# Start-up of the first projection chunk: halved load, split and product for the first two weight pieces, and a shorter tensor warm-up

A Trainium2 kernel in raw Bass, reviewed for correctness before it was run.

## The reference

~~~python
import math
import jax, jax.numpy as jnp
from jax import lax
import numpy as np
D_MODEL = 2048
BATCH = 1
SEQ = 256
DEPTH = 1
CHUNK = 64
HEAD_DIM = 64
T5_HEADS = 16
A_HEADS = T5_HEADS
A_KV_HEADS = 2
A_WINDOW_CHUNKS = 2
A_WIDTH = A_HEADS * HEAD_DIM
B_HEADS = T5_HEADS
B_WIDTH = B_HEADS * HEAD_DIM
B_LATENT = 256
IDX_HEADS = 8
IDX_DIM = 64
TOPK_MAX = 256
B_QBLOCK = 128
C_HEADS = 16
C_WIDTH = C_HEADS * HEAD_DIM
C_PREV_CHUNKS = 8
C_REL_MAX = 256
C_REL_SIZE = CHUNK + C_REL_MAX
T5_PAST_BUCKETS = 24
T5_FUT_BUCKETS = 8
T5_BUCKETS = T5_PAST_BUCKETS + T5_FUT_BUCKETS
T5_PAST_EXACT = 12
T5_FUT_EXACT = 4
T5_MAX_DIST = 128
RMS_EPS = 1e-6
NEG = -1e30
PROJ_SIZES = (
    A_WIDTH, A_KV_HEADS * HEAD_DIM, A_KV_HEADS * HEAD_DIM, A_WIDTH,
    B_WIDTH, B_LATENT, IDX_HEADS * IDX_DIM, IDX_DIM, IDX_HEADS, B_WIDTH,
    C_WIDTH, C_WIDTH, C_WIDTH, C_WIDTH,
    D_MODEL, D_MODEL, D_MODEL,
)
PROJ_COLS = sum(PROJ_SIZES)
kernel_name = "hybrid_chunk_causal_swa_dsa_chunkattn"
def _rmsnorm(x, g):
    xf = x.astype(jnp.float32)
    y = xf * lax.rsqrt(jnp.mean(xf * xf, axis=-1, keepdims=True) + RMS_EPS)
    return (y * g.astype(jnp.float32)).astype(x.dtype)
def _split_cols(p):
    offs = np.cumsum(PROJ_SIZES)[:-1].tolist()
    return jnp.split(p, offs, axis=-1)
def _log_bucket(d, n, exact, max_dist):
    d = jnp.maximum(d, 0)
    df = jnp.maximum(d, 1).astype(jnp.float32)
    large = exact + (jnp.log(df / exact) / math.log(max_dist / exact) * (n - exact)).astype(jnp.int32)
    return jnp.where(d < exact, d, jnp.minimum(large, n - 1))
def _t5_bucket(rel):
    past = _log_bucket(-rel, T5_PAST_BUCKETS, T5_PAST_EXACT, T5_MAX_DIST)
    fut = T5_PAST_BUCKETS + _log_bucket(rel - 1, T5_FUT_BUCKETS, T5_FUT_EXACT, CHUNK)
    return jnp.where(rel > 0, fut, past)
def _band_chunks(t):
    parts = []
    for j in range(A_WINDOW_CHUNKS - 1, 0, -1):
        parts.append(jnp.pad(t[:, :-j], ((0, 0), (j, 0)) + ((0, 0),) * (t.ndim - 2)))
    parts.append(t)
    return jnp.concatenate(parts, axis=2)
def _mixer_a(q, k, v, sink, t5_bias):
    b, s = q.shape[:2]
    nc = s // CHUNK
    grp = A_HEADS // A_KV_HEADS
    w = A_WINDOW_CHUNKS * CHUNK
    q = q.reshape(b, nc, CHUNK, A_KV_HEADS, grp, HEAD_DIM)
    kb = _band_chunks(k.reshape(b, nc, CHUNK, A_KV_HEADS, HEAD_DIM))
    vb = _band_chunks(v.reshape(b, nc, CHUNK, A_KV_HEADS, HEAD_DIM))
    logits = jnp.einsum("bnqgrd,bnkgd->bngrqk", q, kb).astype(jnp.float32) * HEAD_DIM ** -0.5
    qi = jnp.arange(CHUNK, dtype=jnp.int32)
    key_off = jnp.arange(w, dtype=jnp.int32) - (A_WINDOW_CHUNKS - 1) * CHUNK
    rel = key_off[None, :] - qi[:, None]
    bias = t5_bias[:, _t5_bucket(rel)].astype(jnp.float32).reshape(A_KV_HEADS, grp, CHUNK, w)
    valid = (jnp.arange(nc, dtype=jnp.int32)[:, None] * CHUNK + key_off[None, :]) >= 0
    logits = jnp.where(valid[None, :, None, None, None, :], logits + bias, NEG)
    sink_l = sink.astype(jnp.float32).reshape(A_KV_HEADS, grp)[None, None, :, :, None, None]
    m = jnp.maximum(jnp.max(logits, axis=-1, keepdims=True), sink_l)
    p = jnp.exp(logits - m)
    probs = p / (jnp.sum(p, axis=-1, keepdims=True) + jnp.exp(sink_l - m))
    out = jnp.einsum("bngrqk,bnkgd->bnqgrd", probs.astype(vb.dtype), vb)
    return out.reshape(b, s, A_WIDTH)
def _mixer_b(q, ckv, iq, ik, iw, w_uk, w_uv, t5_bias):
    b, s = q.shape[:2]
    nb = s // B_QBLOCK
    k_sel = min(TOPK_MAX, s // 4)
    qs = q.reshape(b, nb, B_QBLOCK, B_HEADS, HEAD_DIM).swapaxes(0, 1)
    iqs = iq.reshape(b, nb, B_QBLOCK, IDX_HEADS, IDX_DIM).swapaxes(0, 1)
    iws = iw.reshape(b, nb, B_QBLOCK, IDX_HEADS).swapaxes(0, 1)
    tpos = jnp.arange(s, dtype=jnp.int32).reshape(nb, B_QBLOCK)
    key_chunk = jnp.arange(s, dtype=jnp.int32) // CHUNK
    def block(args):
        qb, iqb, iwb, tb = args
        rel_h = jax.nn.relu(jnp.einsum("bqhd,bsd->bqhs", iqb, ik).astype(jnp.float32) * IDX_DIM ** -0.5)
        score = jnp.einsum("bqh,bqhs->bqs", iwb.astype(jnp.float32), rel_h) * IDX_HEADS ** -0.5
        adm = key_chunk[None, :] <= (tb // CHUNK)[:, None]
        score = jnp.where(adm[None], score, NEG)
        _, idx = lax.top_k(score, k_sel)
        c_sel = jax.vmap(lambda c, i: c[i])(ckv, idx)
        q_lat = jnp.einsum("bqhd,hdc->bqhc", qb, w_uk)
        logits = jnp.einsum("bqhc,bqkc->bhqk", q_lat, c_sel).astype(jnp.float32) * HEAD_DIM ** -0.5
        rel = idx - tb[None, :, None]
        bias = jnp.moveaxis(jnp.take(t5_bias, _t5_bucket(rel), axis=1), 0, 1).astype(jnp.float32)
        valid = (idx // CHUNK) <= (tb // CHUNK)[None, :, None]
        logits = jnp.where(valid[:, None], logits + bias, NEG)
        p = jax.nn.softmax(logits, axis=-1).astype(c_sel.dtype)
        o_lat = jnp.einsum("bhqk,bqkc->bqhc", p, c_sel)
        return jnp.einsum("bqhc,hcd->bqhd", o_lat, w_uv)
    out = lax.map(block, (qs, iqs, iws, tpos))
    return out.swapaxes(0, 1).reshape(b, s, B_WIDTH)
def _mixer_c(q, k, v, rel_table):
    b, s = q.shape[:2]
    nc = s // CHUNK
    pad = C_PREV_CHUNKS * CHUNK
    band = pad + CHUNK
    q = q.reshape(b, s, C_HEADS, HEAD_DIM)
    k_pad = jnp.pad(k.reshape(b, s, C_HEADS, HEAD_DIM), ((0, 0), (pad, 0), (0, 0), (0, 0)))
    v_pad = jnp.pad(v.reshape(b, s, C_HEADS, HEAD_DIM), ((0, 0), (pad, 0), (0, 0), (0, 0)))
    qi = jnp.arange(CHUNK, dtype=jnp.int32)
    ki = jnp.arange(band, dtype=jnp.int32)
    dist = pad + qi[:, None] - ki[None, :]
    bias = rel_table[:, jnp.clip(dist, -(CHUNK - 1), C_REL_MAX) + CHUNK - 1].astype(jnp.float32)
    def chunk(n):
        qn = lax.dynamic_slice_in_dim(q, n * CHUNK, CHUNK, axis=1)
        kn = lax.dynamic_slice_in_dim(k_pad, n * CHUNK, band, axis=1)
        vn = lax.dynamic_slice_in_dim(v_pad, n * CHUNK, band, axis=1)
        logits = jnp.einsum("bqhd,bkhd->bhqk", qn, kn).astype(jnp.float32) * HEAD_DIM ** -0.5 + bias
        valid = n * CHUNK - pad + ki >= 0
        logits = jnp.where(valid, logits, NEG)
        p = jax.nn.softmax(logits, axis=-1).astype(vn.dtype)
        return jnp.einsum("bhqk,bkhd->bqhd", p, vn)
    out = lax.map(chunk, jnp.arange(nc, dtype=jnp.int32))
    return jnp.moveaxis(out, 0, 1).reshape(b, s, C_WIDTH)
def setup_inputs(seed: int = 0) -> dict:
    key = jax.random.key(seed)
    ks = jax.random.split(key, 14)
    f32 = jnp.float32
    nrm = lambda k, shape, scale: jax.random.normal(k, shape, f32) * scale
    return {
        "x": nrm(ks[0], (BATCH, SEQ, D_MODEL), 1.0),
        "ln_g": 1.0 + nrm(ks[1], (DEPTH, D_MODEL), 0.02),
        "w_in": nrm(ks[2], (DEPTH, D_MODEL, PROJ_COLS), D_MODEL ** -0.5),
        "ckv_g": 1.0 + nrm(ks[3], (DEPTH, B_LATENT), 0.02),
        "w_uk": nrm(ks[4], (DEPTH, B_HEADS, HEAD_DIM, B_LATENT), B_LATENT ** -0.5),
        "w_uv": nrm(ks[5], (DEPTH, B_HEADS, B_LATENT, HEAD_DIM), B_LATENT ** -0.5),
        "sink": nrm(ks[6], (DEPTH, A_HEADS), 0.5),
        "c_rel_bias": nrm(ks[7], (DEPTH, C_HEADS, C_REL_SIZE), 0.2),
        "t5_bias": nrm(ks[8], (T5_HEADS, T5_BUCKETS), 0.2),
        "w_pa": nrm(ks[9], (DEPTH, A_WIDTH, D_MODEL), A_WIDTH ** -0.5),
        "w_pb": nrm(ks[10], (DEPTH, B_WIDTH, D_MODEL), B_WIDTH ** -0.5),
        "w_pc": nrm(ks[11], (DEPTH, C_WIDTH, D_MODEL), C_WIDTH ** -0.5),
        "w_o": nrm(ks[12], (DEPTH, D_MODEL, D_MODEL), D_MODEL ** -0.5),
        "final_g": 1.0 + nrm(ks[13], (D_MODEL,), 0.02),
    }
def reference(x, ln_g, w_in, ckv_g, w_uk, w_uv, sink, c_rel_bias, t5_bias, w_pa, w_pb, w_pc, w_o, final_g):
    for l in range(DEPTH):
        h = _rmsnorm(x, ln_g[l])
        (qa, ka, va, za, qb, ckv, iq, ik, iw, zb, qc, kc, vc, zc, ga, gb, gc) = _split_cols(h @ w_in[l])
        ckv = _rmsnorm(ckv, ckv_g[l])
        ya = _mixer_a(qa, ka, va, sink[l], t5_bias) * jax.nn.silu(za)
        yb = _mixer_b(qb, ckv, iq, ik, iw, w_uk[l], w_uv[l], t5_bias) * jax.nn.silu(zb)
        yc = _mixer_c(qc, kc, vc, c_rel_bias[l]) * jax.nn.silu(zc)
        merged = (jax.nn.sigmoid(ga) * (ya @ w_pa[l])
                  + jax.nn.sigmoid(gb) * (yb @ w_pb[l])
                  + jax.nn.sigmoid(gc) * (yc @ w_pc[l]))
        x = x + merged @ w_o[l]
    return _rmsnorm(x, final_g)
_drawn_inputs = setup_inputs
def setup_inputs(seed=0):
    import zlib
    import numpy as np
    out = dict(_drawn_inputs(seed))
    spreads = {}
    factors = {'ln_g': 5.729,
     'ckv_g': 8.0,
     'sink': 8.0,
     'c_rel_bias': 6.318,
     't5_bias': 4.189,
     'final_g': 2.779}
    for name, (base, spread) in spreads.items():
        noise = np.random.default_rng([zlib.crc32(name.encode()), seed]).standard_normal(out[name].shape)
        drawn = base * np.exp(spread * noise) if base else spread * noise
        out[name] = __import__('jax').numpy.asarray(drawn.astype(out[name].dtype))
    for name, factor in factors.items():
        out[name] = (out[name] * factor).astype(out[name].dtype)
    return out
~~~

## The kernel before

This version passed the check below.

Parts that the change does not touch are left out, as marked.

~~~python
import math
from contextlib import ExitStack
import numpy as np
import concourse.bass as bass
from concourse import mybir
from concourse.alu_op_type import AluOpType as ALU
F32 = mybir.dt.float32
F32R = mybir.dt.float32r
ACT = mybir.ActivationFunctionType
P = 128
SEQ, D = 256, 2048
NT = SEQ // P
KT = D // P
HD = 64
BW = 1024
LAT = 256
IH = 8
CH = 512
EPS, NEG = 1e-6, -1e30
TAKEN = -3e38
SROW = 3 * P
NPAIR = 24
SIZES = dict(qa=1024, ka=128, va=128, za=1024, qb=1024, ckv=256, iq=512, ik=64, iw=8, zb=1024,
             qc=1024, kc=1024, vc=1024, zc=1024, ga=2048, gb=2048, gc=2048)
COL = dict(zip(SIZES, np.cumsum([0] + list(SIZES.values())[:-1]).tolist()))
def branch(b):
    return [k for n in range(4) for k in (("g", b, n), ("P", b, n))]
def quarters(kind, b):
    return [(kind, b, u) for u in range(4)]
CHUNKS = ([("kvc", 0, 0), ("v", 0, 0), ("v", 0, 1), ("iq", 0, 0), ("ik", 0, 0)] + quarters("q", 0) + quarters("z", 0)
          + [k for u in range(4) for k in (("q", 1, u), ("uk", 0, u))]
          + [("q", 2, 0), ("uv", 0, 0), ("q", 2, 1), ("uv", 0, 1), ("q", 2, 2), ("q", 2, 3)]
          + quarters("k", 0) + quarters("z", 1)
          + branch(0) + quarters("z", 2) + branch(1) + branch(2) + quarters("o", 0))
KINDS = [k for k, _, _ in CHUNKS]
PIECES = [{"uk": 1, "uv": 1, "kvc": 8, "iq": 8, "v": 8, "g": 8, "o": 8}.get(k, 4) for k in KINDS]
FIRST = np.cumsum([0] + PIECES).tolist()
NPIECE = FIRST[-1]
AT = {key: c for c, key in enumerate(CHUNKS)}
END = {key: FIRST[c + 1] for key, c in AT.items()}
COPIED = ("kvc", "v", "uv")
SUMMED = ("q", "k", "uk")
KIND_OF = [k for k, n in zip(KINDS, PIECES) for _ in range(n)]
WIDTHS = dict(ik=288, uk=512)
LEAD = 2
RING = 4
WARM_COLD = 9
HELD = 6
def slots():
    yield -1, FIRST[AT["z", 0, 3]]
    whole = [g for g in range(FIRST[AT["q", 1, 0]], END["k", 0, 3]) if KIND_OF[g] in "qk"]
    for i in range(8):
        yield i, whole[2 + 6 * i]
    for b in range(2):
        yield 8 * b + 8, FIRST[AT["z", b + 1, 0]] + 2
        for k in range(7):
            yield 8 * b + 9 + k, FIRST[AT["g", b, 0]] + 2 + 6 * k
    yield 24, FIRST[AT["g", 2, 0]] + 1
SLOT_G = dict(slots())
SLOT_AT = {g: i for i, g in SLOT_G.items()}
def acts_before(c):
    return sum(k in COPIED for k in KINDS[:c])
def dves_before(c):
    return sum(k in COPIED + SUMMED + ("iq", "ik", "z", "P") for k in KINDS[:c])
def sums_before(c):
    return sum({"iq": 4, "z": 2}.get(k, 2 * (k in SUMMED)) for k in KINDS[:c])
def tanhs_before(c):
    return 2 * sum(k in "zg" for k in KINDS[:c])
def tanhs_z(c):
    return 2 * sum(k == "z" for k in KINDS[:c])
def bucket(rel):
    f = np.float32
    def log_bucket(d, n, exact, most):
# ... lines 74 to 76 left out
        return min(exact + int(x), n - 1)
    return 24 + log_bucket(rel - 1, 8, 4, 64) if rel > 0 else log_bucket(-rel, 24, 12, 128)
def hybrid_trunk(nc, x, x_t, w_s, bias, ckv_g, sink, final_g, out):
    x_v = x[0].rearrange("(t p) n -> p t n", p=P)
    out_v = out[0].rearrange("(t p) n -> p t n", p=P)
    with ExitStack() as ctx:
        def sb(name, shape, dt=F32):
            return ctx.enter_context(nc.sbuf_tensor(name, shape, dt))
        def sem(name):
            return ctx.enter_context(nc.semaphore(name))
        raw = sb("raw", [P, RING, 1024])
        w_hi = sb("w_hi", [P, RING, 1024], F32R)
        w_lo = sb("w_lo", [P, RING, 1024], F32R)
        hT = sb("hT", [P, KT, 2, SEQ], F32R)
        ybuf = sb("ybuf", [P, KT, SEQ], F32R)
        merged = sb("merged", [P, NT * D])
        big = sb("big", [P, 16 + 8 * BW])
# ... lines 94 to 131 left out
        y_hi, y_lo = ybuf[:, 0:8, :], ybuf[:, 8:16, :]
        u_hi = ybuf
        u_lo = h_lo
        ln_gT = big[:, 0:KT]
        blocks = big[:, 16:16 + 8 * BW]
        qT = [merged[:, 0:2 * BW].rearrange("p (m s) -> p m s", m=8),
# ... lines 138 to 155 left out
        fin_g = k_b[:, :, :].rearrange("p m s -> p (m s)")
        def x_cols(kt, n=1):
            return big[:, 16 + SEQ * kt:16 + SEQ * (kt + n)]
        bank = [ctx.enter_context(nc.psum_tensor(f"bank{n}", [P, CH], F32)) for n in range(8)]
# ... lines 160 to 193 left out
        uT_hi = sem("uT_hi")
        uT_lo = sem("uT_lo")
        x_scaled = sem("x_scaled")
        hT_hi = sem("hT_hi")
# ... lines 198 to 242 left out
        def halves(g):
            if g >= NPIECE - 2:
                k = 8 * (g - NPIECE + 2)
                return [ybuf[:, n:n + 4, :].rearrange("p k s -> p (k s)") for n in (k, k + 4)]
            return [w[:, g % RING, 0:width(g)] for w in (w_hi, w_lo)]
        def wait(eng, s, value):
            if value > 0:
# ... lines 250 to 252 left out
        def k_rows(p):
            if p < 8:
                return kT_a[:, p // 4, :]
            return (k_b if p < 16 else kT_c)[:, p % 8, :]
        def v_cols(p, kt, h):
            if p < 8:
                return v_a[:, kt, HD * (p // 4):HD * (p // 4 + 1)]
            n = P * (p % 8) + HD * h
            return (v_b if p < 16 else v_c)[:, kt, n:n + HD]
        def t_of(t):
            return slice(2 * P, 3 * P) if t == 0 else slice(0, 2 * P)
        def two(t):
            return t.rearrange("p (b s) -> p b s", b=2)
        block = ctx.enter_context(nc.Block())
        @block.sync
        def _(sp):
            def load(g):
                s, n = g % RING, width(g)
                wait(sp, lo_ready, g - RING + 1)
                sp.dma_start(raw[:, s, 0:n], w_s[g, :, 0:n]).then_inc(raw_in[s], 16)
            def load_bias(p):
                wait(sp, biased, 4 * (p - 1))
                sp.dma_start(bias_t[:, p % 2, :, :], bias[p].rearrange("p (h n) -> p h n", h=2)
                             ).then_inc(bias_in[p % 2], 16)
            bias_at = {FIRST[AT["q", 0, 2]]: 0, FIRST[AT["q", 0, 3]]: 1}
            for p in range(2, NPAIR):
                bias_at[SLOT_G[p - 3] + 10] = p
            sp.dma_start(raw[:, 0, 0:CH], w_s[0, :, 0:CH]).then_inc(raw_half, 16)
            sp.dma_start(raw[:, 0, CH:2 * CH], w_s[0, :, CH:2 * CH]).then_inc(raw_in[0], 16)
            for j in range(1, 8):
                sp.dma_start(x_cols(2 * j, 2), x_t[:, 16 + 2 * SEQ * j:16 + 2 * SEQ * (j + 1)]).then_inc(xT_in[j], 16)
                load(j)
            sp.dma_start(ckvg, ckv_g.to_broadcast([P, LAT])).then_inc(ckvg_in, 16)
            sp.dma_start(sinks[:, 0:16], sink.to_broadcast([P, 16])).then_inc(sink_in, 16)
            for g in range(8, NPIECE):
                load(g)
                if g in (8, 9):
                    sp.dma_start(x_rows[:, g - 8, :], x_v[:, g - 8, :]).then_inc(x_in[g - 8], 16)
                if g in bias_at:
                    load_bias(bias_at[g])
                if g == FIRST[AT["P", 2, 1]]:
                    sp.wait_ge(yT_lo, 6)
                    sp.dma_start(x_res, x_v).then_inc(res_in, 16)
                    sp.dma_start(fin_g, final_g.rearrange("(a n) -> a n", a=1).to_broadcast([P, D])
                                 ).then_inc(fing_in, 16)
            for t in range(NT):
                for u, s, n in ((2, normed, 1), (0, by_act, 1), (3, normed, 2), (1, by_act, 2)):
                    cols = slice(CH * u, CH * (u + 1))
                    sp.wait_ge(s, 2 * t + n)
                    sp.dma_start(out_v[:, t, cols], x_res[:, t, cols]).then_inc(stored, 16)
            sp.wait_ge(stored, 16 * 8)
        @block.gpsimd
        def _(pool):
            def rms(n, src, width, count):
                pool.wait_ge(ssq_ready, count)
                nc.gpsimd.tensor_scalar(mean_sq[:, n, :], src, 1.0 / width, EPS, ALU.mult, ALU.add
# ... lines 309 to 340 left out
        def _(sc):
            def hi(g):
                if g >= NPIECE:
                    return
                s, n = g % RING, width(g)
                sc.wait_ge(raw_in[s], 16 * (g // RING + 1))
                wait(sc, used, END["P", 2, 3] if g >= NPIECE - 2 else g - RING + 1)
                nc.scalar.activation(halves(g)[0], raw[:, s, 0:n], ACT.Copy).then_inc(hi_ready, 1)
            def attend(g):
                if g - 1 in SLOT_AT:
                    i = SLOT_AT[g - 1]
                    if 0 <= i < NPAIR:
                        sc.wait_ge(pT_ready, 2 * i + 2)
                        wait(sc, pv_ready, i)
                        nc.scalar.activation(probsT[:, 1, :], bank[7][:, 0:SROW], ACT.Copy).then_inc(pT1_copied, 1)
                if g - 3 in SLOT_AT:
                    p = SLOT_AT[g - 3] + 1
                    if p < NPAIR:
# ... lines 359 to 365 left out
                        nc.scalar.activation(sink_exp[:, :, :], sink_arg[:, :, :], ACT.Exp).then_inc(exp_ready, 1)
            def uT_group(j):
                sc.wait_ge(xT_in[j], 16)
                for kt in (2 * j, 2 * j + 1):
                    nc.scalar.activation(u_hi[:, kt, :], x_cols(kt), ACT.Copy, scale=ln_gT[:, kt:kt + 1]
                                         ).then_inc(uT_hi, 1)
            def hT_group(k):
                for kt in range(4 * k, 4 * k + 4):
                    sc.wait_ge(x_scaled, kt + 1)
                    nc.scalar.activation(h_hi[:, kt, :], x_cols(kt), ACT.Copy).then_inc(hT_hi, 1)
            def scaled(dst, src):
                return nc.scalar.activation(dst, src, ACT.Copy, scale=rstd[:, 0, 0:1])
            def carry(c, n, scale=1.0):
                sc.wait_ge(used, FIRST[c + 1])
                nc.scalar.activation(gate[:, n % 2, SEQ:CH] if KINDS[c] != "iq" else gate[:, n // 2, SEQ * (n % 2):SEQ * (n % 2 + 1)],
                                     bank[2 * (c % 2) + n][:, SEQ:CH], ACT.Copy, scale=scale).then_inc(carried, 1)
            def yT_split(b, k):
                sc.wait_ge(y_ready, 2 * (8 * b + 4 * k + 4))
                nc.scalar.activation(y_hi[:, 4 * k:4 * k + 4, :], qT[b][:, 4 * k:4 * k + 4, :], ACT.Copy
                                     ).then_inc(yT_hi, 1)
            def copy_chunk(c):
                kind, b, u = CHUNKS[c]
                src = bank[2 * (c % 2)][:, :]
                sc.wait_ge(used, FIRST[c + 1])
                if kind == "v":
                    sc.wait_ge(rstd_ready, 1)
                    scaled(v_c[:, 0, CH * u:CH * (u + 1)], src).then_inc(act_evac, 1)
                else:
                    nc.scalar.copy(v_b[:, 0, CH * u:CH * (u + 1)], src).then_inc(act_evac, 1)
            def tanh_chunk(c):
                sc.wait_ge(used, FIRST[c + 1])
                sc.wait_ge(dve_evac, dves_before(c))
                for t in range(NT):
                    if KINDS[c] == "z":
                        sc.wait_ge(z_sum, tanhs_z(c) + t + 1)
                        src, dst = gate[:, t, SEQ:CH], gate[:, t, 0:SEQ]
                    else:
                        src, dst = bank[2 * (c % 2) + t][:, :], gate[:, t, :]
                    nc.scalar.activation(dst, src, ACT.Tanh, scale=0.5).then_inc(tanh_ready, 1)
            def transpose_hi(n):
                sc.wait_ge(mT_ready, n + 1)
                nc.scalar.activation(h_hi[:, 2 * n:2 * n + 2, :], two(bank[4 + n % 4][:, :]), ACT.Copy
                                     ).then_inc(mT_hi, 1)
            sc.dma_start(big[:, 0:16 + SEQ], x_t[:, 0:16 + SEQ]).then_inc(x0_in[0], 16)
            sc.dma_start(x_cols(1), x_t[:, 16 + SEQ:16 + 2 * SEQ]).then_inc(x0_in[1], 16)
            sc.wait_ge(zeroed, 1)
            nc.scalar.activation(spare[:, :], ones[:, 0:1], ACT.Copy).then_inc(table_in, 1)
            sc.wait_ge(raw_half, 16)
            nc.scalar.activation(w_hi[:, 0, 0:CH], raw[:, 0, 0:CH], ACT.Copy).then_inc(hi_half, 1)
            sc.wait_ge(raw_in[0], 16)
            nc.scalar.activation(w_hi[:, 0, CH:2 * CH], raw[:, 0, CH:2 * CH], ACT.Copy).then_inc(hi_ready, 1)
            sc.wait_ge(x0_in[0], 16)
            uT_group(1)
            hi(1)
            for c, (kind, b, u) in enumerate(CHUNKS):
                for j in range(PIECES[c]):
                    g = FIRST[c] + j
                    if kind == "kvc" and j + LEAD < 8:
                        uT_group(j + LEAD)
                    hi(g + LEAD)
                    attend(g)
                    if (kind, u) == ("v", 0) and j < 4:
                        t, cols = j // 2, slice(D // 2 * (j % 2), D // 2 * (j % 2 + 1))
                        sc.wait_ge(x_in[t], 16)
                        nc.scalar.activation(x_rows[:, t, cols], x_rows[:, t, cols], ACT.Square,
                                             accum_out=ssq_x[:, t, j % 2:j % 2 + 1]).then_inc(sq_x, 1)
                    if (kind, u) == ("v", 0) and j == 6:
                        sc.wait_ge(row_ready, 1)
                        nc.scalar.copy(rstd_row[:, :], bank[7][:, 0:SEQ]).then_inc(row_copied, 1)
                        sc.wait_ge(used, END["kvc", 0, 0])
                        sc.wait_ge(rstd_ready, 1)
                        scaled(k_a[:, 0, :].rearrange("p (g r d) -> p g r d", g=2, r=2),
                               bank[0][:, 0:128].rearrange("p (g d) -> p g d", g=2).unsqueeze(2)
                               .to_broadcast([P, 2, 2, HD]))
                        scaled(v_a[:, 0, :], bank[0][:, 128:256])
                        scaled(ckv[:, 0, :], bank[0][:, 256:512]).then_inc(act_evac, 1)
                    if (kind, u) == ("v", 1) and 1 <= j <= 4:
                        hT_group(j - 1)
# ... lines 444 to 449 left out
                    if kind == "iq" and j == 3:
                        sc.wait_ge(ckvT_ready, 1)
                        sc.wait_ge(used, END["v", 0, 1])
                        nc.scalar.activation(ckvT_hi, two(bank[7][:, :]), ACT.Copy).then_inc(ckvT_hi_ready, 1)
                    if kind == "q" and b == 0:
                        n = 4 * u + j
# ... lines 456 to 483 left out
                if kind in SUMMED + ("iq", "z"):
                    sc.wait_ge(dve_evac, dves_before(c))
                    for n in range(4 if kind == "iq" else 2):
                        carry(c, n, HD ** -0.5 if kind == "q" else 1.0)
                if kind in "zg":
                    tanh_chunk(c)
            for t in range(NT):
# ... lines 491 to 495 left out
                for u in (0, 1):
                    cols = slice(CH * u, CH * (u + 1))
                    nc.scalar.activation(x_res[:, t, cols], x_res[:, t, cols], ACT.Copy, scale=rstd[:, 2, t:t + 1]
                                         ).then_inc(by_act, 1)
        @block.vector
        def _(ve):
            def lo(g):
                if g >= NPIECE:
                    return
                s, n = g % RING, width(g)
                ve.wait_ge(hi_ready, g + 1)
                high, low = halves(g)
                nc.vector.tensor_tensor(low, raw[:, s, 0:n], high.bitcast(F32), ALU.subtract).then_inc(lo_ready, 1)
            def attend(g):
                if g - 1 in SLOT_AT:
# ... lines 511 to 550 left out
                if g - 4 in SLOT_AT:
                    p = SLOT_AT[g - 4] + 1
                    if p < NPAIR:
# ... lines 554 to 559 left out
                        for h in range(2):
                            for t in (1, 0):
                                s = scores[:, h, t_of(t)]
                                nc.vector.tensor_scalar(s, s, r_denom[:, h, t:t + 1], None, ALU.mult
                                                        ).then_inc(norm_ready, 1)
            def uT_group(j):
                for kt in (2 * j, 2 * j + 1):
                    ve.wait_ge(uT_hi, kt - 1)
                    nc.vector.scalar_tensor_tensor(
                        u_lo[:, kt, :], x_cols(kt), ln_gT[:, kt:kt + 1],
                        u_hi[:, kt, :].bitcast(F32), ALU.mult, ALU.subtract).then_inc(uT_lo, 1)
            def uT_first(e):
                ve.wait_ge(x0_in[e], 16)
                nc.vector.tensor_scalar(u_hi[:, e, :], x_cols(e), ln_gT[:, e:e + 1], None, ALU.mult).then_inc(uT_hi0, 1)
                ve.wait_ge(uT_hi0, e + 1)
                nc.vector.scalar_tensor_tensor(u_lo[:, e, :], x_cols(e), ln_gT[:, e:e + 1],
                                               u_hi[:, e, :].bitcast(F32), ALU.mult, ALU.subtract).then_inc(uT_lo, 1)
            def x_scale(k):
                for kt in range(4 * k, 4 * k + 4):
                    nc.vector.scalar_tensor_tensor(x_cols(kt), x_cols(kt), ln_gT[:, kt:kt + 1], rstd_row[:, :],
                                                   ALU.mult, ALU.mult).then_inc(x_scaled, 1)
            def hT_group(j):
                ve.wait_ge(used, FIRST[AT["v", 0, 1]] + j + 1)
                for kt in (2 * j, 2 * j + 1):
                    ve.wait_ge(hT_hi, kt + 1)
                    nc.vector.tensor_tensor(h_lo[:, kt, :], x_cols(kt), h_hi[:, kt, :].bitcast(F32), ALU.subtract
                                            ).then_inc(hT_lo, 1)
            def carried_part(c, n):
# ... lines 588 to 590 left out
            def sum_chunk(c):
                kind, b, u = CHUNKS[c]
                for n in range(4 if kind == "iq" else 2):
                    dst = {"iq": iqT, "q": qT[b], "k": kT_c, "uk": k_b}[kind][:, 2 * u + n, :]
                    ve.wait_ge(carried, sums_before(c) + n + 1)
                    ins = nc.vector.scalar_tensor_tensor(
                        dst, bank[2 * (c % 2) + n][:, 0:SEQ], HD ** -0.5 if kind == "q" else 1.0, carried_part(c, n),
                        ALU.mult, ALU.add)
                ins.then_inc(dve_evac, 1)
            def yT_split(b, k):
                ve.wait_ge(yT_hi, 2 * b + k + 1)
                nc.vector.tensor_tensor(y_lo[:, 4 * k:4 * k + 4, :], qT[b][:, 4 * k:4 * k + 4, :],
                                        y_hi[:, 4 * k:4 * k + 4, :].bitcast(F32), ALU.subtract).then_inc(yT_lo, 1)
            def select_round(n):
                if n == 0:
# ... lines 606 to 615 left out
            def copy_chunk(c):
                kind, b, u = CHUNKS[c]
                src = bank[2 * (c % 2) + 1][:, :]
                ve.wait_ge(used, FIRST[c + 1])
                if kind == "v":
                    ve.wait_ge(rstd_ready, 1)
                    nc.vector.tensor_scalar(v_c[:, 1, CH * u:CH * (u + 1)], src, rstd[:, 0, 1:2], None, ALU.mult
                                            ).then_inc(dve_evac, 1)
                else:
                    nc.vector.tensor_copy(v_b[:, 1, CH * u:CH * (u + 1)], src).then_inc(dve_evac, 1)
            def silu_chunk(c):
# ... lines 627 to 637 left out
            def merge_chunk(c):
                _, b, n = CHUNKS[c]
                ve.wait_ge(used, FIRST[c + 1])
                ve.wait_ge(tanh_ready, tanhs_before(c))
                for t in range(NT):
                    dst = merged_v[:, t, CH * n:CH * (n + 1)]
                    acc = bank[2 * (c % 2) + t][:, :]
                    if b == 0:
                        ins = nc.vector.scalar_tensor_tensor(dst, gate[:, t, :], 1.0, acc, ALU.add, ALU.mult)
                    else:
                        nc.vector.scalar_tensor_tensor(gate[:, t, :], gate[:, t, :], 1.0, acc, ALU.add, ALU.mult
                                                       ).then_inc(p_mul, 1)
# ... lines 650 to 652 left out
                        dst = merged_v[:, t, CH * n:CH * (n + 1)]
                        ins = nc.vector.tensor_tensor(dst, dst, gate[:, t, :], ALU.add)
                ins.then_inc(dve_evac, 1)
            def transpose_lo(n):
                ve.wait_ge(mT_hi, n + 1)
                nc.vector.tensor_tensor(h_lo[:, 2 * n:2 * n + 2, :], two(bank[4 + n % 4][:, :]),
                                        h_hi[:, 2 * n:2 * n + 2, :].bitcast(F32), ALU.subtract).then_inc(mT_lo, 1)
            def residual(u):
                c = AT["o", 0, u]
                ve.wait_ge(used, FIRST[c + 1])
                ve.wait_ge(res_in, 16)
                cols = slice(CH * u, CH * (u + 1))
                for t in range(NT):
                    nc.vector.tensor_tensor(out_rows[:, t, cols], bank[2 * (c % 2) + t][:, :],
                                            x_res[:, t, cols], ALU.add).then_inc(sum_ready, 1)
                ve.wait_ge(fing_in, 16)
                for t in range(NT):
                    ve.wait_ge(sum_ready, NT * u + t + 1)
                    nc.vector.tensor_tensor(x_res[:, t, cols], out_rows[:, t, cols], fin_g[:, cols], ALU.mult
                                            ).then_inc(gained, 1)
            rounds = {("z", 0, 0): 0, ("z", 0, 1): 1, ("z", 0, 2): 2, ("z", 0, 3): 3, ("q", 1, 1): 4, ("q", 1, 3): 5,
                      ("q", 2, 1): 6, ("q", 2, 3): 7}
            nc.vector.memset(h_hi[:, 0:2, :].bitcast(F32), 0.0).then_inc(warm_ready, 1)
            uT_first(0)
            ve.wait_ge(hi_half, 1)
            nc.vector.tensor_tensor(w_lo[:, 0, 0:CH], raw[:, 0, 0:CH], w_hi[:, 0, 0:CH].bitcast(F32),
                                    ALU.subtract).then_inc(lo_half, 1)
            uT_first(1)
            ve.wait_ge(hi_ready, 1)
            nc.vector.tensor_tensor(w_lo[:, 0, CH:2 * CH], raw[:, 0, CH:2 * CH], w_hi[:, 0, CH:2 * CH].bitcast(F32),
                                    ALU.subtract).then_inc(lo_ready, 1)
            uT_group(1)
            lo(1)
            for c, (kind, b, u) in enumerate(CHUNKS):
                for j in range(PIECES[c]):
                    g = FIRST[c] + j
                    if kind == "kvc" and j + LEAD < 8:
                        uT_group(j + LEAD)
                    lo(g + LEAD)
                    attend(g)
                    if (kind, u) == ("v", 0) and j == 4:
                        ve.wait_ge(sq_x, 4)
                        nc.vector.tensor_reduce(ssq[:, :], ssq_x[:, :, :], axis=mybir.AxisListType.X, op=ALU.add
                                                ).then_inc(ssq_ready, 1)
                    if (kind, u) == ("v", 0) and j == 5:
                        ve.wait_ge(rstd_ready, 1)
                        ve.wait_ge(ident_ready, 1)
                        for t in range(NT):
                            nc.vector.tensor_scalar(rstd_diag[:, t, :], ident[:, :], rstd[:, 0, t:t + 1], None, ALU.mult
                                                    ).then_inc(diag_ready, 1)
                    if (kind, u) == ("v", 0) and j == 6:
                        ve.wait_ge(used, END["kvc", 0, 0])
                        ve.wait_ge(rstd_ready, 1)
                        r = rstd[:, 0, 1:2]
                        nc.vector.tensor_scalar(
                            k_a[:, 1, :].rearrange("p (g r d) -> p g r d", g=2, r=2),
                            bank[1][:, 0:128].rearrange("p (g d) -> p g d", g=2).unsqueeze(2)
# ... lines 710 to 717 left out
                    if (kind, u) == ("v", 0) and j == 7:
                        ve.wait_ge(row_copied, 1)
                        ve.wait_ge(uT_lo, KT)
                        ve.wait_ge(uT_hi, KT - 2)
                        x_scale(0)
                    if (kind, u) == ("v", 1) and j < 3:
# ... lines 724 to 734 left out
                    if kind == "iq" and j == 3:
                        ve.wait_ge(ckvT_hi_ready, 1)
                        nc.vector.tensor_tensor(ckvT_lo, two(bank[7][:, :]), ckvT_hi.bitcast(F32), ALU.subtract
                                                ).then_inc(ckvT_lo_ready, 1)
                    if kind == "q" and b == 0:
                        n = 4 * u + j
                        if 4 <= n <= 7:
                            for h in (2 * (n - 4), 2 * (n - 4) + 1):
# ... lines 743 to 745 left out
                                for t in (1, 0):
                                    w, cols = iw[:, t, h:h + 1], t_of(t)
                                    if h == 0:
                                        ins = nc.vector.tensor_scalar(work[:, cols], scores[:, 0, cols], w, None,
                                                                      ALU.mult)
                                    else:
                                        ins = nc.vector.scalar_tensor_tensor(work[:, cols], scores[:, h % 2, cols], w,
                                                                             work[:, cols], ALU.mult, ALU.add)
# ... lines 754 to 773 left out
                if kind == "ik":
                    ve.wait_ge(used, FIRST[c + 1])
                    for r in (slice(0, HD), slice(HD, P)):
                        nc.vector.tensor_copy(ikT[r, :], bank[0][0:HD, 0:SEQ])
# ... lines 778 to 795 left out
            for t in range(NT):
                if t == 0:
                    ve.wait_ge(row0_done, 1)
                else:
                    ve.wait_ge(used, NPIECE)
                nc.vector.tensor_tensor(out_rows[:, t, cols], bank[2 * (c % 2) + t][:, :], x_res[:, t, cols], ALU.add
                                        ).then_inc(sum_ready, 1)
# ... lines 803 to 810 left out
        def _(pe):
# ... lines 812 to 814 left out
            def banks_free(c):
                kind = KINDS[c - 2] if c >= 2 else None
                if kind in COPIED:
                    pe.wait_ge(act_evac, acts_before(c - 1))
# ... lines 819 to 824 left out
            def parts(g, n):
                return [w.rearrange("p (k n) -> p k n", n=n) for w in halves(g)]
            def rows_step(g, c, e, kt, n_kt, hi_t, lo_t, ts=range(NT)):
                wh, wl = parts(g, CH)
                for t in ts:
# ... lines 830 to 835 left out
            def cols_step(g, c, e, kt, n_kt, hl_t, _):
                n_blk = 4 if KINDS[c] == "iq" else 2
                wh, wl = parts(g, n_blk * P)
                for n in range(n_blk):
# ... lines 840 to 844 left out
            def product(c, j, hi_t, lo_t):
                g = FIRST[c] + j
                kind = KINDS[c]
                step, n_kt = (cols_step, 4) if kind in "qkz" else (cols_step if kind in ("iq", "uk") else rows_step, 2)
                pe.wait_ge(lo_ready, g + 1)
                for e in range(n_kt):
                    ins = step(g, c, e, n_kt * j + e, n_kt * PIECES[c], hi_t, lo_t)
                ins.then_inc(used, 1)
            def attend(i):
                p = i - 1
# ... lines 855 to 882 left out
                    for t in (1, 0):
                        for h in range(2):
                            r = slice(HD * h, HD * (h + 1))
                            cols = t_of(t)
                            ins = mm(bank[4 + h][:, cols], qT[p // 8][r, p % 8, t * P:(t + 1) * P],
                                     k_rows(p)[r, 0:cols.stop - cols.start], start=True, stop=True)
                    ins.then_inc(scored, 1)
                if 0 <= i < NPAIR:
                    pe.wait_ge(norm_ready, 4 * i + 4)
                    wait(pe, pT0_copied, i)
                    wait(pe, pT1_copied, i)
                    for h in range(2):
                        for blk in range(3):
                            ins = transpose(bank[6 + h][:, blk * P:(blk + 1) * P],
                                            scores[:, h, blk * P:(blk + 1) * P])
                        ins.then_inc(pT_ready, 1)
            def transpose_merged(k):
                wait(pe, mT_lo, k - 3)
                for e in range(2):
                    for t in range(NT):
                        ins = transpose(bank[4 + k % 4][:, e * SEQ + t * P:e * SEQ + (t + 1) * P],
                                        merged_v[:, t, (2 * k + e) * P:(2 * k + e + 1) * P])
                ins.then_inc(mT_ready, 1)
            pe.wait_ge(warm_ready, 1)
            for _ in range(WARM_COLD + 4):
                mm(bank[3][:, :], h_hi[:, 0, 0:P], h_hi[:, 0:2, :], start=True, stop=True)
            pe.wait_ge(lo_half, 1)
            pe.wait_ge(uT_lo, 1)
            rows_step(0, 0, 0, 0, KT, u_hi, u_lo)
            pe.wait_ge(lo_ready, 1)
            pe.wait_ge(uT_lo, 2)
            rows_step(0, 0, 1, 1, KT, u_hi, u_lo).then_inc(used, 1)
            for c, (kind, b, u) in enumerate(CHUNKS):
                banks_free(c)
                for j in range(PIECES[c]):
                    g = FIRST[c] + j
                    if g >= NPIECE - HELD:
                        pe.wait_ge(lo_ready, g + 1)
                        for e in range(2):
                            ins = rows_step(g, c, e, 2 * j + e, KT, h_hi, h_lo, (0,))
                        if g == NPIECE - 1:
                            ins.then_inc(row0_done, 1)
                    elif kind == "kvc":
                        if j > 0:
                            pe.wait_ge(uT_lo, 2 * (j + 1))
                            product(c, j, u_hi, u_lo)
                    elif kind == "v":
                        product(c, j, u_hi, u_lo)
                        if u == 0 and j == 5:
                            pe.wait_ge(diag_ready, 2)
                            pe.wait_ge(zeroed, 1)
                            for t in range(NT):
                                ins = mm(bank[7][:, t * P:(t + 1) * P], ones[:, :], rstd_diag[:, t, :],
                                         start=True, stop=True)
                            ins.then_inc(row_ready, 1)
                    elif kind == "iq":
                        pe.wait_ge(hT_lo, 2 * j + 2)
                        product(c, j, hT, None)
                        if j == 2:
                            pe.wait_ge(ckv_normed, 2)
                            pe.wait_ge(row_copied, 1)
                            for cc in range(2):
                                for t in range(NT):
                                    ins = transpose(bank[7][:, cc * SEQ + t * P:cc * SEQ + (t + 1) * P],
                                                    ckv[:, t, cc * P:(cc + 1) * P])
                            ins.then_inc(ckvT_ready, 1)
                    elif kind == "ik":
                        pe.wait_ge(lo_ready, g + 1)
                        wh, wl = (w[:, g % RING, 0:288].rearrange("p (k n) -> p k n", k=4) for w in (w_hi, w_lo))
                        acc = bank[2 * (c % 2)][0:72, 0:SEQ]
                        for e in range(4):
                            kt = 4 * j + e
                            mm(acc, wh[:, e, :], h_hi[:, kt, :], start=kt == 0, stop=False)
                            mm(acc, wh[:, e, :], h_lo[:, kt, :], start=False, stop=False)
                            ins = mm(acc, wl[:, e, :], h_hi[:, kt, :], start=False, stop=kt == KT - 1)
                        ins.then_inc(used, 1)
                    elif kind == "uk":
                        pe.wait_ge(ckvT_lo_ready, 1)
# ... lines 961 to 971 left out
                    elif kind in "qkz":
                        product(c, j, hT, None)
                    else:
                        product(c, j, h_hi, h_lo)
                    if g in SLOT_AT:
# ... lines 977 to 1014 left out
            for g in range(NPIECE - HELD, NPIECE):
                for e in range(2):
                    ins = rows_step(g, AT["o", 0, 3], e, 2 * (g - FIRST[AT["o", 0, 3]]) + e, KT, h_hi, h_lo, (1,))
                ins.then_inc(used, 1)
_INS = ["x", "x_t", "w_s", "bias", "ckv_g", "sink", "final_g"]
def packed(inputs):
# ... lines 1021 to 1057 left out
def kernel(**inputs):
# ... lines 1059 to 1065 left out
    for name in _INS:
        a = _np.ascontiguousarray(laid[name])
        arrays[f"in_{name}_dram"] = a
        args.append(nc.dram_tensor(f"in_{name}_dram", a.shape, _mybir.dt.from_np(a.dtype), kind="ExternalInput").ap())
    args.append(nc.dram_tensor("out_dram", (1, SEQ, D), _mybir.dt.float32, kind="ExternalOutput").ap())
# ... lines 1071 to 1074 left out
~~~

## The change

The kernel already brought in weight piece 0 as two half-width DMAs, so that its hi/lo split and first products could begin before the whole piece had landed. This version gives piece 1 the same treatment by turning the start-up code on the scalar, vector and tensor queues into loops over `g in range(2)`, and on the sync queue into a loop over `j in range(8)` with an `if j < 2` branch. The generic `kvc` step on the tensor engine then begins at `j > 1`. The warm-up before the first real product is cut from 13 matmuls to `WARM = 10`.

~~~diff
--- before.py
+++ after.py
@@ -43,9 +43,9 @@
 KIND_OF = [k for k, n in zip(KINDS, PIECES) for _ in range(n)]
 WIDTHS = dict(ik=288, uk=512)
 LEAD = 2
 RING = 4
-WARM_COLD = 9
+WARM = 10
 HELD = 6
 def slots():
     yield -1, FIRST[AT["z", 0, 3]]
     whole = [g for g in range(FIRST[AT["q", 1, 0]], END["k", 0, 3]) if KIND_OF[g] in "qk"]
@@ -276,13 +276,17 @@
                              ).then_inc(bias_in[p % 2], 16)
             bias_at = {FIRST[AT["q", 0, 2]]: 0, FIRST[AT["q", 0, 3]]: 1}
             for p in range(2, NPAIR):
                 bias_at[SLOT_G[p - 3] + 10] = p
-            sp.dma_start(raw[:, 0, 0:CH], w_s[0, :, 0:CH]).then_inc(raw_half, 16)
-            sp.dma_start(raw[:, 0, CH:2 * CH], w_s[0, :, CH:2 * CH]).then_inc(raw_in[0], 16)
-            for j in range(1, 8):
-                sp.dma_start(x_cols(2 * j, 2), x_t[:, 16 + 2 * SEQ * j:16 + 2 * SEQ * (j + 1)]).then_inc(xT_in[j], 16)
-                load(j)
+            for j in range(8):
+                if j > 0:
+                    sp.dma_start(x_cols(2 * j, 2), x_t[:, 16 + 2 * SEQ * j:16 + 2 * SEQ * (j + 1)]
+                                 ).then_inc(xT_in[j], 16)
+                if j < 2:
+                    sp.dma_start(raw[:, j, 0:CH], w_s[j, :, 0:CH]).then_inc(raw_half, 16)
+                    sp.dma_start(raw[:, j, CH:2 * CH], w_s[j, :, CH:2 * CH]).then_inc(raw_in[j], 16)
+                else:
+                    load(j)
             sp.dma_start(ckvg, ckv_g.to_broadcast([P, LAT])).then_inc(ckvg_in, 16)
             sp.dma_start(sinks[:, 0:16], sink.to_broadcast([P, 16])).then_inc(sink_in, 16)
             for g in range(8, NPIECE):
                 load(g)
@@ -409,15 +413,16 @@
             sc.dma_start(big[:, 0:16 + SEQ], x_t[:, 0:16 + SEQ]).then_inc(x0_in[0], 16)
             sc.dma_start(x_cols(1), x_t[:, 16 + SEQ:16 + 2 * SEQ]).then_inc(x0_in[1], 16)
             sc.wait_ge(zeroed, 1)
             nc.scalar.activation(spare[:, :], ones[:, 0:1], ACT.Copy).then_inc(table_in, 1)
-            sc.wait_ge(raw_half, 16)
-            nc.scalar.activation(w_hi[:, 0, 0:CH], raw[:, 0, 0:CH], ACT.Copy).then_inc(hi_half, 1)
-            sc.wait_ge(raw_in[0], 16)
-            nc.scalar.activation(w_hi[:, 0, CH:2 * CH], raw[:, 0, CH:2 * CH], ACT.Copy).then_inc(hi_ready, 1)
-            sc.wait_ge(x0_in[0], 16)
-            uT_group(1)
-            hi(1)
+            for g in range(2):
+                if g == 1:
+                    sc.wait_ge(x0_in[0], 16)
+                    uT_group(1)
+                sc.wait_ge(raw_half, 16 * (g + 1))
+                nc.scalar.activation(w_hi[:, g, 0:CH], raw[:, g, 0:CH], ACT.Copy).then_inc(hi_half, 1)
+                sc.wait_ge(raw_in[g], 16)
+                nc.scalar.activation(w_hi[:, g, CH:2 * CH], raw[:, g, CH:2 * CH], ACT.Copy).then_inc(hi_ready, 1)
             for c, (kind, b, u) in enumerate(CHUNKS):
                 for j in range(PIECES[c]):
                     g = FIRST[c] + j
                     if kind == "kvc" and j + LEAD < 8:
@@ -673,17 +678,19 @@
             rounds = {("z", 0, 0): 0, ("z", 0, 1): 1, ("z", 0, 2): 2, ("z", 0, 3): 3, ("q", 1, 1): 4, ("q", 1, 3): 5,
                       ("q", 2, 1): 6, ("q", 2, 3): 7}
             nc.vector.memset(h_hi[:, 0:2, :].bitcast(F32), 0.0).then_inc(warm_ready, 1)
             uT_first(0)
-            ve.wait_ge(hi_half, 1)
-            nc.vector.tensor_tensor(w_lo[:, 0, 0:CH], raw[:, 0, 0:CH], w_hi[:, 0, 0:CH].bitcast(F32),
-                                    ALU.subtract).then_inc(lo_half, 1)
-            uT_first(1)
-            ve.wait_ge(hi_ready, 1)
-            nc.vector.tensor_tensor(w_lo[:, 0, CH:2 * CH], raw[:, 0, CH:2 * CH], w_hi[:, 0, CH:2 * CH].bitcast(F32),
-                                    ALU.subtract).then_inc(lo_ready, 1)
-            uT_group(1)
-            lo(1)
+            for g in range(2):
+                ve.wait_ge(hi_half, g + 1)
+                nc.vector.tensor_tensor(w_lo[:, g, 0:CH], raw[:, g, 0:CH], w_hi[:, g, 0:CH].bitcast(F32),
+                                        ALU.subtract).then_inc(lo_half, 1)
+                if g == 0:
+                    uT_first(1)
+                ve.wait_ge(hi_ready, g + 1)
+                nc.vector.tensor_tensor(w_lo[:, g, CH:2 * CH], raw[:, g, CH:2 * CH],
+                                        w_hi[:, g, CH:2 * CH].bitcast(F32), ALU.subtract).then_inc(lo_ready, 1)
+                if g == 0:
+                    uT_group(1)
             for c, (kind, b, u) in enumerate(CHUNKS):
                 for j in range(PIECES[c]):
                     g = FIRST[c] + j
                     if kind == "kvc" and j + LEAD < 8:
@@ -903,16 +910,17 @@
                         ins = transpose(bank[4 + k % 4][:, e * SEQ + t * P:e * SEQ + (t + 1) * P],
                                         merged_v[:, t, (2 * k + e) * P:(2 * k + e + 1) * P])
                 ins.then_inc(mT_ready, 1)
             pe.wait_ge(warm_ready, 1)
-            for _ in range(WARM_COLD + 4):
+            for _ in range(WARM):
                 mm(bank[3][:, :], h_hi[:, 0, 0:P], h_hi[:, 0:2, :], start=True, stop=True)
-            pe.wait_ge(lo_half, 1)
-            pe.wait_ge(uT_lo, 1)
-            rows_step(0, 0, 0, 0, KT, u_hi, u_lo)
-            pe.wait_ge(lo_ready, 1)
-            pe.wait_ge(uT_lo, 2)
-            rows_step(0, 0, 1, 1, KT, u_hi, u_lo).then_inc(used, 1)
+            for g in range(2):
+                pe.wait_ge(lo_half, g + 1)
+                pe.wait_ge(uT_lo, 2 * g + 1)
+                rows_step(g, 0, 0, 2 * g, KT, u_hi, u_lo)
+                pe.wait_ge(lo_ready, g + 1)
+                pe.wait_ge(uT_lo, 2 * g + 2)
+                rows_step(g, 0, 1, 2 * g + 1, KT, u_hi, u_lo).then_inc(used, 1)
             for c, (kind, b, u) in enumerate(CHUNKS):
                 banks_free(c)
                 for j in range(PIECES[c]):
                     g = FIRST[c] + j
@@ -922,9 +930,9 @@
                             ins = rows_step(g, c, e, 2 * j + e, KT, h_hi, h_lo, (0,))
                         if g == NPIECE - 1:
                             ins.then_inc(row0_done, 1)
                     elif kind == "kvc":
-                        if j > 0:
+                        if j > 1:
                             pe.wait_ge(uT_lo, 2 * (j + 1))
                             product(c, j, u_hi, u_lo)
                     elif kind == "v":
                         product(c, j, u_hi, u_lo)
~~~

## The check

The check is the build for the chip, then a run in the instruction-level simulator with its race detector on. The run must end, and the outputs must be finite and agree with the reference within bounds. The ways it can end:

A. it passes
B. a data race: two accesses to the same memory (SBUF, PSUM or DRAM) that nothing orders, a PSUM bank conflict among them
C. a semaphore race: a wait that different increments can meet, or an increment or clear that is not ordered with a wait and can change what the wait sees
D. deadlock or hang: instructions wait on each other for ever, whether the build finds the cycle, the simulator stops, or the run times out
E. NaN or inf turns up in an output or on the way
F. wrong values: finite, but they differ from the reference by more than the check allows
G. a read of memory that was never written or still holds another tile's data, or an access out of bounds
H. the build refuses the kernel: no space, an operand or instruction that the hardware rules do not allow, or a check of the builder such as low-precision accumulation
I. the chip stops the program with an error

## The review, before the run

**Load semaphores, the place of least trust.** SP now issues four half loads for two pieces: `sp.dma_start(raw[:, j, 0:CH], w_s[j, :, 0:CH]).then_inc(raw_half, 16)` and the second half on `raw_in[j]`.
- The second halves have a semaphore each, `raw_in[0]` and `raw_in[1]`.
- The first halves of pieces 0 and 1 share `raw_half`.
- SP issues raw[0] first half, raw[0] second half, x columns for j=1, then raw[1] first half, with no wait between them. Both DMAs on `raw_half` are therefore in flight together.

ScalarE waits `sc.wait_ge(raw_half, 16 * (g + 1))`. For g=0 this asks for 16 out of a possible 32.
- The Trainium skill's DMA page says a DMA's 16 increments come from up to 16 engines that finish independently. It says one queue does not complete in FIFO order, and that two DMAs in flight must not share a semaphore that is waited on part-way.
- Fifteen increments from piece 0 and one from piece 1 meet the wait, with part of `raw[:, 0, 0:CH]` still stale.
- Nothing else orders the read. The `raw_in[0]` wait comes after the first activation.
- The wait for 32 at g=1 is sound, because it needs both DMAs in full.

In the old code `raw_half` had one producer. The other mid-stream load waits shown also keep one transfer per semaphore: `xT_in[j]`, `x0_in[0]` and `x0_in[1]`, `x_in[g - 8]`. `raw_in[s]` is reused only after `wait(sp, lo_ready, g - RING + 1)`. `stored` is shared, but it is waited on only at its full total, 16 * 8. The new partial wait is the only one shown that breaks this.

**Compute semaphores.** `hi_half` and `hi_ready` reach 1, 2 from ScalarE in order. `lo_half` and `lo_ready` reach 1, 2 from VectorE in order. Each has one producing engine, so the `g + 1` waits are unambiguous.

**Deadlock.**
- ScalarE does piece 0, then `uT_group(1)` (`uT_hi` 1, 2), then piece 1.
- VectorE does `uT_first(0)`, lo half 0, `uT_first(1)`, second half 0, `uT_group(1)` (`uT_lo` 3, 4), then piece 1.
- PE waits `uT_lo` 1, 2, 3, 4 and `lo_half` or `lo_ready` 1, 1, 2, 2. All are produced without waiting on PE, so there is no cycle.

**PE arithmetic.** `rows_step(g, 0, e, 2 * g + e, ...)` covers kt 0 to 3. The loop resumes at j=2 with kt=4. Pieces 0 and 1 each increment `used` once, so later counts hold.

**x operands.** `u_hi` for kt 2 and 3 is written by ScalarE. VectorE waits for `uT_hi` 1 and 2 before it raises `uT_lo` 3 and 4, so the order reaches PE.

**Slot reuse.** `load(5)` waits `lo_ready` 2, which follows both subtractions of piece 1. `hi(5)` waits `used` 2 and `raw_in[1]` at 32, which matches one earlier 16 on that semaphore. `lo(5)` follows `hi(5)`. The first in-loop calls are `hi(2)` and `lo(2)`, so piece 1 is split exactly once.

**Warm-up.** It still writes `bank[3]` from zeroed `h_hi`. Ten trips instead of thirteen change only timing, and the next use of bank 3 starts a new group.

**Shapes and numerics.** Piece 1 has the default width 1024, so `0:CH` and `CH:2 * CH` cover it. The split formula and accumulation order are unchanged.

The remaining doubt is whether the detector treats two DMAs from one queue as ordered. The completion rules say they are not. The ambiguous wait itself should be reported first, ahead of a data race on `raw`.

A 0.19, B 0.06, C 0.71, D 0.01, E 0.005, F 0.01, G 0.005, H 0.005, I 0.005

Forecast: C

## The result

The version failed with a semaphore race.

~~~text
SemaphoreRace: Activation (I-849) waits for semaphore $114 raw_half >= 16, which can be met by SP (I-52) (incremented it to 16) and also by SP (I-55) (incremented it to 32): on hardware the wait may pass after either.
~~~

## The repair

A later version passed the same check. Against the failing version:

~~~diff
--- before.py
+++ after.py
@@ -156,19 +156,19 @@
         fin_g = k_b[:, :, :].rearrange("p m s -> p (m s)")
         def x_cols(kt, n=1):
             return big[:, 16 + SEQ * kt:16 + SEQ * (kt + n)]
         bank = [ctx.enter_context(nc.psum_tensor(f"bank{n}", [P, CH], F32)) for n in range(8)]
         x0_in = [sem(f"x0_in{e}") for e in range(2)]
         xT_in = [sem(f"xT_in{j}") for j in range(8)]
         x_in = [sem(f"x_in{t}") for t in range(NT)]
         sink_in = sem("sink_in")
         ckvg_in = sem("ckvg_in")
-        raw_half = sem("raw_half")
+        raw_half = [sem(f"raw_half{j}") for j in range(2)]
         raw_in = [sem(f"raw_in{s}") for s in range(RING)]
         bias_in = [sem(f"bias_in{s}") for s in range(2)]
         res_in = sem("res_in")
         fing_in = sem("fing_in")
         stored = sem("stored")
         hi_half = sem("hi_half")
         lo_half = sem("lo_half")
         hi_ready = sem("hi_ready")
         lo_ready = sem("lo_ready")
@@ -276,19 +276,19 @@
                              ).then_inc(bias_in[p % 2], 16)
             bias_at = {FIRST[AT["q", 0, 2]]: 0, FIRST[AT["q", 0, 3]]: 1}
             for p in range(2, NPAIR):
                 bias_at[SLOT_G[p - 3] + 10] = p
             for j in range(8):
                 if j > 0:
                     sp.dma_start(x_cols(2 * j, 2), x_t[:, 16 + 2 * SEQ * j:16 + 2 * SEQ * (j + 1)]
                                  ).then_inc(xT_in[j], 16)
                 if j < 2:
-                    sp.dma_start(raw[:, j, 0:CH], w_s[j, :, 0:CH]).then_inc(raw_half, 16)
+                    sp.dma_start(raw[:, j, 0:CH], w_s[j, :, 0:CH]).then_inc(raw_half[j], 16)
                     sp.dma_start(raw[:, j, CH:2 * CH], w_s[j, :, CH:2 * CH]).then_inc(raw_in[j], 16)
                 else:
                     load(j)
             sp.dma_start(ckvg, ckv_g.to_broadcast([P, LAT])).then_inc(ckvg_in, 16)
             sp.dma_start(sinks[:, 0:16], sink.to_broadcast([P, 16])).then_inc(sink_in, 16)
             for g in range(8, NPIECE):
                 load(g)
                 if g in (8, 9):
                     sp.dma_start(x_rows[:, g - 8, :], x_v[:, g - 8, :]).then_inc(x_in[g - 8], 16)
@@ -412,19 +412,19 @@
                                      ).then_inc(mT_hi, 1)
             sc.dma_start(big[:, 0:16 + SEQ], x_t[:, 0:16 + SEQ]).then_inc(x0_in[0], 16)
             sc.dma_start(x_cols(1), x_t[:, 16 + SEQ:16 + 2 * SEQ]).then_inc(x0_in[1], 16)
             sc.wait_ge(zeroed, 1)
             nc.scalar.activation(spare[:, :], ones[:, 0:1], ACT.Copy).then_inc(table_in, 1)
             for g in range(2):
                 if g == 1:
                     sc.wait_ge(x0_in[0], 16)
                     uT_group(1)
-                sc.wait_ge(raw_half, 16 * (g + 1))
+                sc.wait_ge(raw_half[g], 16)
                 nc.scalar.activation(w_hi[:, g, 0:CH], raw[:, g, 0:CH], ACT.Copy).then_inc(hi_half, 1)
                 sc.wait_ge(raw_in[g], 16)
                 nc.scalar.activation(w_hi[:, g, CH:2 * CH], raw[:, g, CH:2 * CH], ACT.Copy).then_inc(hi_ready, 1)
             for c, (kind, b, u) in enumerate(CHUNKS):
                 for j in range(PIECES[c]):
                     g = FIRST[c] + j
                     if kind == "kvc" and j + LEAD < 8:
                         uT_group(j + LEAD)
                     hi(g + LEAD)
~~~

## Why

The fault is in the sync queue's load loop together with the matching wait on ScalarE. For `j < 2` the loop issues `sp.dma_start(raw[:, j, 0:CH], w_s[j, :, 0:CH]).then_inc(raw_half, 16)`. The first halves of pieces 0 and 1 therefore both count on the one semaphore `raw_half`.

In code order SP issues four DMAs here:
- piece 0 first half, on `raw_half`
- piece 0 second half, on `raw_in[0]`
- the x columns for j=1, on `xT_in[1]`
- piece 1 first half, on `raw_half` again

No `wait` stands between them, so both `raw_half` transfers can be in flight together.

ScalarE asks `sc.wait_ge(raw_half, 16 * (g + 1))`. At g=0 that is 16, while the two transfers together can raise the semaphore to 32. The value 16 can thus be made up of parts of both.

For example, fifteen engines finish their share of piece 0, and one of those also finishes its share of piece 1. The sum is 16, but the sixteenth engine's share of `raw[:, 0, 0:CH]` has not landed. ScalarE would then read those bytes.

The message names the same wait and the same two transfers: "raw_half >= 16, which can be met by SP (I-52) (incremented it to 16) and also by SP (I-55) (incremented it to 32)". Only two SP instructions increment `raw_half`, so in program order I-52 is trip j=0 and I-55 is trip j=1. The gap of three fits the second half, the x columns and the next first half. Only trip g=0 waits for 16, so I-849 is that wait.

The wait for 32 at g=1 is not ambiguous, because it needs both transfers in full. The old code was safe because `raw_half` had a single DMA and a single wait.

The repair declares `raw_half = [sem(f"raw_half{j}") for j in range(2)]`. The DMA increments `raw_half[j]`, and ScalarE waits `sc.wait_ge(raw_half[g], 16)`. Each semaphore now has one transfer, and 16 can mean only that all of it has landed. This is a cure: the count is tied to the data that is read, and both transfers may still overlap.

The three places belong together. They are the whole repair, and the repaired version passed. The following are unchanged in it and had no part in the fault:
- `WARM = 10`
- the PE loop with `2 * g + e` indexing and `if j > 1`
- the VectorE loop
- the shared `hi_half` and `lo_half` counters

Those two counters are shared safely, since each is raised in order by one compute engine, one instruction at a time.

The evidence does not settle whether the detector would also have reported a data race on `raw`, since only the first failure is shown. It also does not show how far an output would have been off.

## On a chip

It can do harm on a chip. The Trainium skill's page "DMA: Bandwidth & Descriptors" says engines finish independently and that two in-flight DMAs sharing a semaphore let a partial wait pass early; it reports stale partitions seen on trn2 in one test program. Here ScalarE could round stale bytes into `w_hi[:, 0, 0:CH]`, but whether that happens often in this kernel, and how much it would change the output, is not shown.

## The review in hindsight

The review chose C and named the semaphore, the wait and the two producers before the run. The deciding step was counting what could be on `raw_half` when ScalarE asks for 16: "For g=0 this asks for 16 out of a possible 32." It first established that SP has no wait between the two DMAs, and then gave the split of fifteen and one that meets the wait without piece 0 being complete.

It also separated the sound wait for 32 from the unsound wait for 16, and the safe counters `hi_half` and `lo_half` from the DMA semaphore. Its claim that this was the only partial wait of the kind shown is supported by the repair, which changes nothing else and passes.

Its closing doubt, whether the detector orders two DMAs of one queue, was settled by the message, which treats either DMA as able to meet the wait. No real flaw stands out.

## What to carry to other kernels

When a start-up step written for one item becomes a loop over several, look at each DMA semaphore that had a single producer and ask how many transfers on it can now be in flight. A wait for less than the total in flight does not say whose data has landed, even when all the DMAs come from one queue. Give each in-flight transfer its own semaphore, or wait only for the full total of all transfers that can have been issued on it by then. For cumulative counts of 1, 2, … from compute instructions, check that each wait can be met by only one set of increments, as when a single engine raises them in order, each on completion of the instruction that produced the data.
